# A change to a kernel

A Trainium2 kernel in raw Bass. Each change is traced through the code before it is run; then its result is given, and at the end why.

## The inputs

From the reference program:

~~~python
D_MODEL = 1024
BATCH = 1
SEQ = 512
DEPTH = 1
DEC_BATCH = 1
DEC_SEQ = 64
PAST_LEN = 512
CHUNK = 64
Q_BLOCK = 128
EPS = 1e-6
SSM_HEADS = 16
SSM_HEAD_DIM = 64
SSM_INNER = SSM_HEADS * SSM_HEAD_DIM
SSM_GROUPS = 2
SSM_STATE = 128
CONV_W = 4
CONV_DIM = SSM_INNER + 2 * SSM_GROUPS * SSM_STATE
SB_HEADS = 8
SB_HEAD_DIM = 64
SB_INNER = SB_HEADS * SB_HEAD_DIM
MEM_LEN = 256
MEM_HEADS = 4
MEM_HEAD_DIM = D_MODEL // MEM_HEADS
MOE_GROUPS = 4
EXPERTS_PER_GROUP = 4
N_EXPERTS = MOE_GROUPS * EXPERTS_PER_GROUP
TOP_K_INNER = 2
D_FF_EXPERT = 512
IN_SIZES = (SSM_INNER, CONV_DIM, SSM_HEADS, SB_INNER, SB_INNER, SB_INNER, D_MODEL, D_MODEL)
IN_COLS = sum(IN_SIZES)
kernel_name = "hybrid_ssd_stickbreak_hmoe_stream_step"
~~~

The reference program's inputs, by name, type and shape:

~~~text
x_prompt: float32 [1, 512, 1024]
x_sample: float32 [1, 64, 1024]
cache_sb_k: float32 [1, 1, 512, 8, 64]
cache_sb_v: float32 [1, 1, 512, 8, 64]
state_ssm: float32 [1, 1, 16, 64, 128]
state_conv: float32 [1, 1, 3, 1536]
cache_mem_k: float32 [1, 1, 256, 4, 256]
cache_mem_v: float32 [1, 1, 256, 4, 256]
mem_prompt: float32 [1, 256, 1024]
norm_mix: float32 [1, 1024]
w_in: float32 [1, 1024, 6160]
conv_w: float32 [1, 4, 1536]
conv_b: float32 [1, 1536]
dt_bias: float32 [1, 16]
a_log: float32 [1, 16]
d_skip: float32 [1, 16]
ssm_norm: float32 [1, 1024]
w_ssm_br: float32 [1, 1024, 1024]
w_sb_br: float32 [1, 512, 1024]
w_out: float32 [1, 1024, 1024]
norm_mem_q: float32 [1, 1024]
norm_mem_kv: float32 [1, 1024]
w_mem_q: float32 [1, 1024, 1024]
w_mem_kv: float32 [1, 1024, 2048]
w_mem_o: float32 [1, 1024, 1024]
norm_ffn: float32 [1, 1024]
w_group_router: float32 [1, 1024, 4]
w_expert_router: float32 [1, 1024, 16]
w_gate_e: float32 [1, 16, 1024, 512]
w_up_e: float32 [1, 16, 1024, 512]
w_down_e: float32 [1, 16, 512, 1024]
norm_final: float32 [1024]
~~~

## The kernel

This version passes the check below. Parts that the changes do not touch are left out, as marked.

~~~python
from contextlib import ExitStack
import numpy as np
import concourse.bass as bass
from concourse import mybir
F32 = mybir.dt.float32
F32R = mybir.dt.float32r
U32 = mybir.dt.uint32
BF16 = mybir.dt.bfloat16
ACT = mybir.ActivationFunctionType
ALU = mybir.AluOpType
AX = mybir.AxisListType
P = 128
# ... lines 13 to 19 left out
NH, HD, NS = 16, 64, 128
# ... lines 21 to 23 left out
CONV_C = 12
EPS = 1e-6
TS = NC_ * P
# ... lines 27 to 51 left out
    def view(self, *shape):
        return shaped(self.flat(int(np.prod(shape))), shape)
# ... lines 54 to 72 left out
def bc(ap, shape):
    return ap.to_broadcast(list(shape))
def encoder_step(nc, I, O):
    ctx = ExitStack()
    with ctx:
# ... lines 78 to 83 left out
        A = Arena(nc, WORDS)
        r32 = A.rounded
        ps = ctx.enter_context(nc.psum_tensor("ps", [P, 8 * 512], F32))
        bank = lambda b, n=1: ps[:, b * 512:(b + n) * 512]
# ... lines 88 to 98 left out
        IDENT = A.view(P)
# ... lines 100 to 108 left out
        DP = A.view(8)
# ... lines 110 to 132 left out
        mix = A.mark()
        VEC = A.view(P)
        CTXR = A.view(P)
        KR = A.view(NC_, 512)
        VR = A.view(NC_, 512)
        PVR = A.view(4, 512)
        QT = A.view(4, T)
        KTA = A.view(4, 9 * P)
        att = A.mark()
        XS = A.view(NC_, D)
        MR = A.view(2, D)
        A.back(att + NC_ * D)
        PKR = A.view(4, 512)
        A.back(att)
        ZSB = [A.view(1280) for _ in range(3)]
        LB = [A.view(1280) for _ in range(2)]
        A.back(mix)
        XC = A.view(CONV_C, TS)
        ZS = A.view(KD, T)
        ssd = A.mark()
        XR = [A.view(584) for _ in range(3)]
        CV = [A.view(580) for _ in range(2)]
        UD, AD = A.view(T), A.view(T)
        TAIL = A.view(2, 3, CONV_C)
        TAILR = A.view(2, P)
        DTA, RST = A.view(TS), A.view(TS)
        ssd2 = A.mark()
# ... lines 160 to 166 stand in the diff
        A.back(ssd2)
        DTT, CUM = (A.view(TS) for _ in range(2))
        SELP = A.view(NH, HD)
        CE.append(SELP.rearrange("p h q -> p (h q)").rearrange("p (h t) -> p h t", t=P))
        DIAG = A.view(NC_, NH)
        CR, DR, TE, CD, WRW = (A.view(NC_, NH) for _ in range(5))
        H0R = HO = A.view(8, P)
        A.back(base)
        XD = [A.view(512) for _ in range(2)]
# ... lines 176 to 182 stand in the diff
        GS = [A.view(T) for _ in range(2)]
        GB = [A.view(T) for _ in range(2)]
        assert A.at <= mix + CONV_C * TS
        A.back(mix)
        RB = A.view(T)
        SQT = [A.view(T) for _ in range(2)]
        A.back(ssd)
        MGH, MGH_F, MGH_END = A.guarded(KD, T)
        ZSH = A.view(KD, T)
        M1 = [A.view(T)]
        A.back(base)
        YSBTH = A.view(4, T)
        M1.append(A.view(T))
        A.back(mix)
        A.back(mix - 4 * T)
        OT, OT_F, OT_END = A.guarded(KD, T)
        HTH2 = OT
        QM, OTH_F, OTH_END = A.guarded(KD, T)
        OTH = QM
        MKV = A.view(2, 2 * D)
        MC = A.view(2, 2, D)
        late = A.mark()
        KM = A.view(2, KD, ML)
        MTH = A.view(KD, ML)
        A.back(late + 2 * KD * ML)
        PX = [A.view(ML) for _ in range(2)]
        PT = [A.view(2, T) for _ in range(2)]
# ... lines 210 to 312 left out
            parts, width = tiles[n]
            return width * sum(src.shape[1] for _, src in parts)
        def tile_view(buf, n):
            return buf[:, 0:tile_words(n)].rearrange("p (k n) -> p k n", n=tiles[n][1])
        def w_hi(n):
            return r32(tile_view(HI[n % NHI] if n < W_MO + 2 else HI_MO[n - W_MO - 2], n))
        def w_lo(n):
            return r32(tile_view(RAW[n % NRAW], n))
        def split_high(act, n):
            if NHI <= n < W_MO + 2:
                act.wait_ge(*retire[n - NHI])
            act.wait_ge(ring_loaded[n % NRAW], landed[n])
            nc.scalar.copy(w_hi(n), tile_view(RAW[n % NRAW], n)).then_inc(wh_ready, 1)
        def split_low(dve, n):
            dve.wait_ge(wh_ready, n + 1)
            raw = tile_view(RAW[n % NRAW], n)
            nc.vector.tensor_tensor(r32(raw), raw, w_hi(n), ALU.subtract).then_inc(wl_ready, 1)
        A_HT, A_YSB, A_ZS, A_MG, A_MT, A_HT2, A_OT = 0, 5, 6, 14, 22, 23, 28
        def act_high(hi, src):
            nc.scalar.copy(r32(hi), src).then_inc(ah_ready, 1)
        def act_low(dve, count, src, hi):
            dve.wait_ge(ah_ready, count)
            nc.vector.tensor_tensor(r32(src), src, r32(hi), ALU.subtract).then_inc(al_ready, 1)
        xb_psum, xr_ready, conv_done, xc_ready = (sem(n) for n in ("xb_psum", "xr_ready", "conv_done", "xc_ready"))
        zt_psum, zt_ready = sem("zt_psum"), sem("zt_ready")
        dt_psum = sem("dt_psum")
        dve_dt, act_dt = sem("dve_dt"), sem("act_dt")
        pads = sem("pads")
# ... lines 341 to 350 stand in the diff
        (gs_psum, gb_psum, br_psum, sb_psum, gs_ready, gb_ready, m1_done, m2_done, mg_ready) = (
            sem(n) for n in ("gs_psum", "gb_psum", "br_psum", "sb_psum", "gs_ready", "gb_ready", "m1_done",
                             "m2_done", "mg_ready"))
        wo_psum, x1_ready = sem("wo_psum"), sem("x1_ready")
        mkv_psum, mkv_rows, km_psum, km_ready = (sem(n) for n in ("mkv_psum", "mkv_rows", "km_psum", "km_ready"))
        Q_MEM = 4
        (ms_psum, nm_ready, px_ready, rr_ready, pn_ready, pt_psum, pt_ready, ot_psum, ot_ready) = (
            sem(n) for n in ("ms_psum", "nm_ready", "px_ready", "rr_ready", "pn_ready", "pt_psum", "pt_ready",
                             "ot_psum", "ot_ready"))
        mo_psum, x2_ready = sem("mo_psum"), sem("x2_ready")
        retire = {}
        for first, count, psum, groups in ((W_K, 4, kv_psum, NC_), (W_Q, 2, q_psum, 2), (W_X, 6, xb_psum, 2),
                                           (W_Z, 4, zt_psum, 2), (W_DT, 1, dt_psum, 1), (W_O, 4, wo_psum, NC_),
                                           (W_KV, 8, mkv_psum, 2), (W_MQ, 4, q_psum, 2), (W_MO, 4, mo_psum, NC_)):
            for j in range(count):
                retire[first + j] = (psum, groups * (j + 1) + (Q_MEM if first == W_MQ else 0))
        for c in range(KD):
            retire[W_M + 2 * c] = (gb_psum, c + 1)
            retire[W_M + 2 * c + 1] = (sb_psum, c + 1)
        conv_step = sem("conv_step")
        wr_loaded, hn_stored = sem("wr_loaded"), sem("hn_stored")
        lg_psum, route, route_exp, pos_psum, g_ready, g_psum = (
            sem(n) for n in ("lg_psum", "route", "route_exp", "pos_psum", "g_ready", "g_psum"))
        route_const, idx_ready, gains_loaded = sem("route_const"), sem("idx_ready"), sem("gains_loaded")
        mring_loaded = [sem(f"mring_loaded{i}") for i in range(NMRAW)]
        xg_loaded = [sem(f"xg_loaded{i}") for i in range(NXG)]
        y_stored = [sem(f"y_stored{i}") for i in range(2)]
# ... lines 378 to 395 left out
        def norm_stat(i, src, n, scratch):
            sl = slice(i, i + 1)
# ... lines 398 to 402 left out
        def norm_scale(dve, i, src, n, dst, reused):
# ... lines 404 to 406 left out
            nc.vector.tensor_scalar(dst, src, RI[:n, i:i + 1], None, ALU.mult).then_inc(xn_ready, 1)
        def norm_banks(i, b0):
            return bank(b0 + 2 * (i % 2), 2).rearrange("p (c n) -> p c n", c=KD)
        def norm_turn(pe, i, src, n, b0):
# ... lines 411 to 413 left out
            for c in range(KD):
                last = nc.tensor.transpose(norm_banks(i, b0)[:, c, 0:n], src[:, c * P:(c + 1) * P], IDENT[:n, :n])
            last.then_inc(tp_psum, 1)
        def norm_gain(dve, i, gain, n, b0, dst):
            dve.wait_ge(tp_psum, i + 1)
            nc.vector.tensor_tensor(dst, norm_banks(i, b0)[:, :, 0:n], bc(gain.unsqueeze(2), [P, KD, n]),
                                    ALU.mult).then_inc(ht_ready, 1)
# ... lines 421 to 439 left out
        def one_hot(dve, e, buf):
            nc.vector.tensor_tensor(buf, bc(IOTA.unsqueeze(1), [P, NC_, P]),
                                    bc(POSB[:, :, e:e + 1], [P, NC_, P]), ALU.is_equal).then_inc(g_ready, 1)
        def row_index(dve, e0, e1):
            slots = bank(7)[:, 5 * e0:5 * e1].rearrange("p (e n) -> p e n", n=5)
            go(dve, nc.vector.tensor_copy(TMP2[:, 0, e0:e1], slots[:, :, 0]))
            nc.vector.scalar_tensor_tensor(out=IDX.bitcast(U32)[:, e0:e1], in0=TMP2[:, 0, e0:e1], scalar=float(P),
                                           in1=slots[:, :, 1], op0=ALU.mult, op1=ALU.add).then_inc(idx_ready, 1)
        def route_dve(dve):
            v = nc.vector
            b3 = lambda a: bc(a.unsqueeze(2), [P, NC_, 4])
            g4 = lambda a: a.rearrange("p c (g k) -> p c g k", g=4)
            of_k = lambda a: bc(a.unsqueeze(2), [P, NC_, 4, 4])
            of_g = lambda a: bc(a.unsqueeze(3), [P, NC_, 4, 4])
# ... lines 454 to 456 left out
            def first_largest(eq, oh):
                go(dve, v.tensor_tensor(eq, eq, bc(W4.unsqueeze(1), [P, NC_, 4]), ALU.mult))
# ... lines 459 to 463 left out
            go(dve, v.tensor_tensor(g4(S1), g4(le), of_g(OHG), ALU.mult))
            go(dve, v.tensor_reduce(LSEL, S1.rearrange("p c (g k) -> p c k g", g=4), AX.X, ALU.add))
# ... lines 466 to 468 left out
            go(dve, v.scalar_tensor_tensor(out=L2, in0=OH1, scalar=-BIG, in1=LSEL, op0=ALU.mult, op1=ALU.add))
# ... lines 470 to 472 left out
            go(dve, v.tensor_tensor(EQ, OH1, OH2, ALU.add))
            go(dve, v.tensor_tensor(g4(MK), of_k(EQ), of_g(OHG), ALU.mult))
# ... lines 475 to 482 left out
            go(dve, v.scalar_tensor_tensor(out=POSM, in0=pos, scalar=1.0, in1=MK, op0=ALU.add, op1=ALU.mult))
            go(dve, v.tensor_scalar(POSB, POSM, -1.0, float(P), ALU.add, ALU.min))
# ... lines 485 to 492 left out
        def gate_columns(dve):
            v = nc.vector
            g4 = lambda a: a.rearrange("p c (g k) -> p c g k", g=4)
            of_g = lambda a: bc(a.unsqueeze(3), [P, NC_, 4, 4])
            for s_, oh in ((S1, OH1), (S2, OH2)):
                go(dve, v.tensor_tensor(g4(s_), bc(oh.unsqueeze(2), [P, NC_, 4, 4]), of_g(OHG), ALU.mult))
            dve.wait_ge(route_exp, 2)
            go(dve, v.tensor_reduce(SM, E4, AX.X, ALU.add))
            go(dve, v.reciprocal(PSEL, SM))
            go(dve, v.tensor_scalar(DEN, EX, 1.0, None, ALU.add))
            go(dve, v.reciprocal(GA, DEN))
            go(dve, v.tensor_tensor(GA, GA, PSEL, ALU.mult))
            go(dve, v.tensor_tensor(GB_, GA, EX, ALU.mult))
            b16 = lambda a: bc(a.unsqueeze(2), [P, NC_, NE])
            go(dve, v.tensor_tensor(DW, S1, b16(GA), ALU.mult))
            go(dve, v.tensor_tensor(TMP, S2, b16(GB_), ALU.mult))
            go(dve, v.tensor_tensor(DW, DW, TMP, ALU.add))
# ... lines 510 to 514 left out
        def gates_out(dve, e0, e1):
# ... lines 516 to 518 left out
            go(dve, v.tensor_tensor(GATE2[:, e0:e1], GATE[:, e0:e1], slots[:, :, 3], ALU.add))
            v.tensor_tensor(GATE[:, e0:e1], GATE2[:, e0:e1], slots[:, :, 4], ALU.add).then_inc(idx_ready, 1)
# ... lines 521 to 527 left out
        def rows_step(dve):
# ... lines 529 to 531 left out
            go(dve, v.tensor_scalar(POSM, POSM, -1.0, None, ALU.add))
            go(dve, v.tensor_scalar(TMP2, POSP, float(P), None, ALU.is_ge))
            for j in range(2, NC_):
                go(dve, v.scalar_tensor_tensor(out=TMP2, in0=POSP, scalar=float(P * j), in1=TMP2, op0=ALU.is_ge, op1=ALU.add))
            go(dve, v.scalar_tensor_tensor(out=POSP, in0=TMP2, scalar=float((NE - 1) * P), in1=POSP, op0=ALU.mult, op1=ALU.add))
            go(dve, v.tensor_tensor(POSP, POSP, bc(ECAP.unsqueeze(1), [P, NC_, NE]), ALU.add))
            for s_, r, i in ((S1, R1F, 0), (S2, R2F, 1)):
                go(dve, v.tensor_tensor(TMP, POSP, s_, ALU.mult))
                go(dve, v.tensor_reduce(r, TMP, AX.X, ALU.add))
# ... lines 541 to 610 left out
        def expert_high(act, t):
# ... lines 612 to 616 left out
            nc.scalar.copy(e_hi(t), e_raw(t)).then_inc(wh_ready, 1)
# ... lines 618 to 644 left out
        def turn_tokens(src):
            rows = src.rearrange("t (p k) -> t k p", k=KD)
            for c in range(KD):
                last = nc.tensor.transpose(bank(0, 2)[:, c * P:(c + 1) * P], rows[:, c, :], IDENT)
# ... lines 649 to 653 left out
        def turn_hidden(he):
            rows = he.rearrange("t (p k) -> t k p", k=4)
            for c in range(4):
                last = nc.tensor.transpose(bank(4)[:, c * P:(c + 1) * P], rows[:, c, :], IDENT)
# ... lines 658 to 758 left out
        def experts_dve(dve):
# ... lines 760 to 769 left out
            for e in range(NE):
# ... lines 771 to 781 left out
                nc.vector.tensor_tensor(HE, bank(3), SG, ALU.mult).then_inc(he_ready, 1)
# ... lines 783 to 846 left out
        def overflow_dve(e, j):
            dve = nc.vector
            dve.tensor_scalar(PC.unsqueeze(2), POSM[:, :, bass.ds(e, 1)], -float(P * j), None, ALU.add).then_inc(g_ready, 1)
            dve.tensor_copy(TWO.unsqueeze(2), TW[:, :, bass.ds(e, 1), :]).then_inc(g_ready, 1)
            dve.wait_ge(g_ready, NE + nth(e, j, 3) - 1)
            dve.tensor_tensor(GM[0], bc(IOTA.unsqueeze(1), [P, NC_, P]), bc(PC.unsqueeze(2), [P, NC_, P]),
# ... lines 853 to 856 left out
            dve.tensor_tensor(GATEO[:, 0:1], SLOTO[:, 2:3], SLOTO[:, 3:4], ALU.add).then_inc(idx_ready, 1)
            dve.wait_ge(idx_ready, 12 + nth(e, j, 4))
            dve.tensor_tensor(GATEO[:, 1:2], GATEO[:, 0:1], SLOTO[:, 4:5], ALU.add).then_inc(idx_ready, 1)
            dve.scalar_tensor_tensor(out=IDXO.bitcast(U32), in0=SLOTO[:, 0:1], scalar=float(P), in1=SLOTO[:, 1:2],
                                     op0=ALU.mult, op1=ALU.add).then_inc(idx_ready, 1)
# ... lines 862 to 865 left out
            dve.tensor_tensor(HE, bank(3), SG, ALU.mult).then_inc(he_ready, 1)
# ... lines 867 to 939 left out
        def moe_dve(dve):
# ... lines 941 to 944 left out
            def finish(m):
                n = CH[m][1]
                dve.wait_ge(ri_ready, N_F + m + 1)
                nc.vector.scalar_tensor_tensor(out=X[:n, m, :], in0=X[:n, m, :], scalar=RI[:n, 17 + m:18 + m], in1=NF[:n, :],
                                               op0=ALU.mult, op1=ALU.mult).then_inc(fin_ready, 1)
            for m, (_, n) in enumerate(CH):
                dve.wait_ge(fin_loaded[m % 2], 32 * (m // 2 + 1))
                nc.vector.tensor_tensor(X[:n, m, :], X[:n, m, :], XG[2 * (m % 2)][:n, :], ALU.add).then_inc(y1_sum, 1)
                dve.wait_ge(y1_sum, m + 1)
                nc.vector.tensor_tensor(X[:n, m, :], X[:n, m, :], XG[2 * (m % 2) + 1][:n, :], ALU.add).then_inc(x3_ready, 1)
# ... lines 955 to 964 left out
        def _(sp):
# ... lines 966 to 989 left out
            sp.dma_start(H0R, I["state_ssm"][0, 0].rearrange("h q n -> (h q) n").rearrange("(b p) n -> p b n", p=P)
# ... lines 991 to 1007 left out
        def _(pool):
            for m in (IDENT, ):
# ... lines 1010 to 1015 left out
            for m, op, step, cm in ((IDENT, ALU.not_equal, -1, 1), (TSUF, ALU.is_ge, -1, 1),
                                    (TINC, ALU.is_ge, 1, -1), (TSTR, ALU.is_gt, 1, -1)):
                pool.affine_select(out=m, in_=m, compare_op=op, fill=1.0 if m is IDENT else 0.0, base=0,
# ... lines 1019 to 1029 left out
                if u < SBH:
                    for kc in range(4):
                        v = buf[:, OFF[kc]:OFF[kc] + P]
                        last = pool.affine_select(out=v, in_=v, compare_op=ALU.is_gt, fill=0.0, base=0,
                                                  pattern=[[1, P]], channel_multiplier=-1)
                else:
                    v = buf[:, 1024:1280].rearrange("p (h t) -> p h t", h=4)
                    last = pool.affine_select(out=v, in_=v, compare_op=ALU.is_gt, fill=0.0, base=0,
                                              pattern=[[0, 4], [1, LS]], channel_multiplier=-1)
                last.then_inc(done, 1)
            for u in range(U_ + 1):
                if u < U_:
                    pool.wait_ge(sp_raw, u + 1)
                    mask(u, LB[u % 2], sp_ready)
                if u >= 1:
                    pool.wait_ge(w_raw, u)
                    mask(u - 1, ZSB[(u - 1) % 3], w_ready)
            pool.wait_ge(ysb_ready, 5)
            pool.wait_ge(out_stored, 16 * KV_STORES)
            nc.gpsimd.memset(XC[:, :, T:TS], 0.0).then_inc(pads, 1)
            for s, name in ((0, "conv_prompt"), (1, "conv_sample")):
                pool.wait_ge(tail_rows, s + 1)
                out_dma(pool, O[name][0, 0].rearrange("j (c p) -> (j c) p", p=P), TAILR[0:36, s, :])
            pool.wait_ge(out_stored, 16 * stored[0])
            pool.wait_ge(dve_dt, 7)
            nc.gpsimd.memset(HS[:, 0], 0.0).then_inc(pads, 1)
            for v in range(10):
                c, g = divmod(v, 2)
# ... lines 1058 to 1071 stand in the diff
            for t in range(4):
                pool.wait_ge(mkv_rows, 4 * (t + 1))
                name = ("mem_k_prompt", "mem_v_prompt")[t // 2]
                dst = O[name][0, 0].rearrange("(m p) h d -> p m (h d)", p=P)[:, :, 512 * (t % 2):512 * (t % 2) + 512]
                out_dma(pool, dst, MKV[:, :, 512 * t:512 * (t + 1)], late_stored)
            moe_pool(pool)
        def mem_out(act, h):
            for dc in range(2):
                act.wait_ge(ot_psum, 2 * h + dc + 1)
                nc.scalar.copy(OT[:, 2 * h + dc, :], bank(4 + 2 * dc, 2)[:, 0:T]).then_inc(ot_ready, 1)
                act.wait_ge(ot_ready, 2 * h + dc + 1)
                act_high(OTH[:, 2 * h + dc, :], OT[:, 2 * h + dc, :])
        def act_ht(i):
            t0, n = CH[i]
            nc.scalar.wait_ge(ht_ready, i + 1)
            act_high(HTH[:, :, t0:t0 + n], HT[:, :, t0:t0 + n])
        def cum_banks(v):
            return bank(1 if v % 2 == 0 else 4, 2).rearrange("p (h t) -> p h t", h=8)
        def exp_and_ln():
            nc.scalar.preload_act_table_set("natural_log_exp_and_others")
        @block.scalar
        def _(act):
            for name, r in (("norm_mix", 0), ("norm_mem_kv", 8), ("ssm_norm", 16), ("norm_mem_q", 24), ("norm_ffn", 32),
                            ("conv_b", 40)):
                v = I[name][0].rearrange("(r p) -> r p", p=P)
                act.dma_start(VEC[r:r + v.shape[0], :], v).then_inc(vec_loaded, 16)
            act.dma_start(VEC[52:100, :], I["conv_w"][0].rearrange("j (c p) -> (j c) p", p=P)).then_inc(vec_loaded, 16)
            exp_and_ln()
# ... lines 1100 to 1111 left out
            for i in range(20):
# ... lines 1113 to 1115 left out
                nc.scalar.copy((KR, VR)[t // 2][:n, m, 256 * (t % 2):256 * (t % 2) + 256], bank(4 + i % 4)[:n, 0:256]).then_inc(kv_rows, 1)
# ... lines 1117 to 1120 left out
            for b in range(9):
                act.wait_ge(kt_psum, b + 1)
                nc.scalar.copy(KTA[:, :, b * P:(b + 1) * P],
# ... lines 1124 to 1140 left out
            for i in range(CONV_C + 1):
                if i < CONV_C:
# ... lines 1143 to 1147 left out
                    nc.scalar.copy(XR[i % 3][:, 3:3 + h], b[:, 0:h])
                    nc.scalar.copy(XR[i % 3][:, 3 + h:515], b[:, 512:512 + LP - h])
                    nc.scalar.copy(XR[i % 3][:, 518:582], b[:, 512 + LP - h:512 + h]).then_inc(xr_ready, 1)
                    if i % 2:
                        split_high(act, W_X + 2 + i // 2)
                if i >= 1:
                    j = i - 1
                    act.wait_ge(conv_done, j + 1)
                    nc.scalar.activation(XC[:, j, 0:LP], CV[j % 2][:, 0:512], ACT.Silu)
                    nc.scalar.activation(XC[:, j, LP:T], CV[j % 2][:, 515:579], ACT.Silu).then_inc(xc_ready, 1)
            for i in range(KD):
                act.wait_ge(zt_psum, i + 1)
                nc.scalar.activation(halves(ZS[:, i, :]), pair(2 * (i % 2)), ACT.Silu).then_inc(zt_ready, 1)
                if i % 2:
                    split_high(act, W_Z + 2 + i // 2)
            exp_and_ln()
            act.wait_ge(dve_dt, 1)
            nc.scalar.activation(AD[0:NH, :], UD[0:NH, :], ACT.Abs).then_inc(act_dt, 1)
            act.wait_ge(act_dt, 1)
            nc.scalar.activation(AD[0:NH, :], AD[0:NH, :], ACT.Exp, scale=-1.0).then_inc(act_dt, 1)
            act.wait_ge(act_dt, 2)
            nc.scalar.activation(AD[0:NH, :], AD[0:NH, :], ACT.Ln, bias=1.0).then_inc(act_dt, 1)
            nc.scalar.activation(HCOL[0:NH, 3:4], HCOL[0:NH, 1:2], ACT.Exp).then_inc(act_dt, 1)
            split_high(act, W_M + 1)
            act.wait_ge(pre_dve, 4)
            nc.scalar.activation(TE, TE, ACT.Exp).then_inc(pre_act, 1)
            act.wait_ge(pre_psum, 2)
# ... lines 1175 to 1180 stand in the diff
                b = cum_banks(v)
                nc.scalar.activation(CE[v % 2], b, ACT.Exp).then_inc(ec_ready, 1)
                for h in range(8):
                    last = nc.scalar.activation(SEG[v % 2][:, h, :], b[:, h, :], ACT.Relu, scale=-1.0,
                                                bias=CR[:, c, 8 * g + h:8 * g + h + 1])
                last.then_inc(seg_done, 1)
                act.wait_ge(seg_done, v + 1)
                nc.scalar.activation(SEG[v % 2], SEG[v % 2], ACT.Exp, scale=-1.0).then_inc(e_ready, 1)
            for i in range(KD):
                act.wait_ge(yz_done, 10)
                if i >= 2:
                    act.wait_ge(ssq_psum, i - 1)
                nc.scalar.activation(SQT[i % 2], ZS[:, i, :], ACT.Square).then_inc(sq_ready, 1)
            act.wait_ge(ssq_psum, KD)
            nc.scalar.activation(RB, bank(0, 2)[:, 0:T], ACT.Ln, scale=1.0 / D, bias=CST[:, 0:1]).then_inc(rb_ln, 1)
            act.wait_ge(rb_ln, 1)
            nc.scalar.activation(RB, RB, ACT.Exp, scale=-0.5).then_inc(rb_ready, 1)
            act.wait_ge(intra_psum, 10)
            act_high(YSBTH, YSBT)
            act.wait_ge(out_stored, 16 * MIX_STORES)
            for i in range(KD):
                act.wait_ge(yn_ready, i + 1)
                act_high(ZSH[:, i, :], ZS[:, i, :])
            for c in range(KD):
                act.wait_ge(gs_psum, c + 1)
                if c >= 2:
                    act.wait_ge(m1_done, c - 1)
# ... lines 1208 to 1221 left out
            for t in range(8):
                for m in range(2):
                    act.wait_ge(mkv_psum, 2 * t + m + 1)
                    nc.scalar.copy(MKV[:, m, 256 * t:256 * (t + 1)], bank((2 * t + m) % 4)[:, 0:256]).then_inc(mkv_rows, 1)
# ... lines 1226 to 1257 left out
        def _(dve):
# ... lines 1259 to 1299 left out
            for i in range(4):
                dve.wait_ge(q_psum, i + 1)
                nc.vector.tensor_scalar(halves(QT[:, i, :]), pair(2 * (i % 2)), HD ** -0.5, None,
                                        ALU.mult).then_inc(q_ready, 1)
# ... lines 1304 to 1316 left out
            for u in range(U_ + 2):
                if u < U_:
# ... lines 1319 to 1324 left out
                    nc.vector.scalar_tensor_tensor(out=LB[u % 2], in0=ZSB[u % 3], scalar=0.0, in1=LB[u % 2],
                                                   op0=ALU.max, op1=ALU.add).then_inc(sp_raw, 1)
# ... lines 1327 to 1335 left out
            nc.vector.tensor_copy(SELP[0:NH], bc(IDENT[0:NH, 0:NH].unsqueeze(2), [NH, NH, HD])).then_inc(vec_ready, 1)
            for i in range(CONV_C):
# ... lines 1338 to 1341 left out
                nc.vector.tensor_copy(xr[:, 515:518].unsqueeze(2), ctxv).then_inc(conv_step, 1)
                dve.wait_ge(xr_ready, i + 1)
                dve.wait_ge(conv_step, 4 * i + 1)
                nc.vector.tensor_copy(TAIL[:, 0, :, i:i + 1], xr[:, 512:515].unsqueeze(2))
                nc.vector.tensor_copy(TAIL[:, 1, :, i:i + 1], xr[:, 579:582].unsqueeze(2))
                nc.vector.tensor_scalar(cv[:, 0:579], xr[:, 0:579], CW[:, 0, i:i + 1], CB[:, i:i + 1],
                                        ALU.mult, ALU.add).then_inc(conv_step, 1)
                for j in range(1, 4):
                    dve.wait_ge(conv_step, 4 * i + 1 + j)
                    o = nc.vector.scalar_tensor_tensor(out=cv[:, 0:579], in0=xr[:, j:j + 579],
                                                       scalar=CW[:, j, i:i + 1], in1=cv[:, 0:579],
                                                       op0=ALU.mult, op1=ALU.add)
# ... lines 1354 to 1359 left out
            nc.vector.tensor_copy(DP, bank(7)[:, 240:248]).then_inc(vec_ready, 1)
# ... lines 1361 to 1364 left out
            nc.vector.tensor_scalar(halves(UD[0:NH, :]), pair(0, NH), HCOL[0:NH, 0:1], None, ALU.add).then_inc(dve_dt, 1)
# ... lines 1366 to 1369 left out
            dve.wait_ge(act_dt, 3)
            nc.vector.scalar_tensor_tensor(out=DTT[0:NH, 0:T], in0=UD[0:NH, :], scalar=0.0, in1=AD[0:NH, :],
                                           op0=ALU.max, op1=ALU.add).then_inc(dve_dt, 1)
            dve.wait_ge(act_dt, 4)
            dve.wait_ge(dve_dt, 4)
            nc.vector.tensor_scalar(DTA[0:NH, :], DTT[0:NH, :], HCOL[0:NH, 3:4], -1.0, ALU.mult, ALU.mult).then_inc(dve_dt, 1)
            dve.wait_ge(dve_dt, 5)
            nc.vector.tensor_tensor_scan(CUM[0:NH, :], RST[0:NH, :], DTA[0:NH, :], 0.0, ALU.mult, ALU.add).then_inc(dve_dt, 1)
            dve.wait_ge(dve_dt, 6)
            last_cum = CUM[0:NH, :].rearrange("p (c t) -> p c t", t=P)[:, :, P - 1:P]
            nc.vector.tensor_tensor(DIAG[0:NH], bc(IDENT[0:NH, 0:NH].unsqueeze(1), [NH, NC_, NH]),
                                    bc(last_cum, [NH, NC_, NH]), ALU.mult).then_inc(dve_dt, 1)
            dve.wait_ge(pre_psum, 2)
            p7 = lambda a: bank(7)[:, a:a + 80].rearrange("p (c h) -> p c h", c=NC_)
            nc.vector.tensor_copy(CR, p7(0)).then_inc(pre_dve, 1)
            nc.vector.tensor_copy(DR, p7(80)).then_inc(pre_dve, 1)
            dve.wait_ge(pre_psum, 1)
            dve.wait_ge(pads, 2)
            nc.vector.tensor_copy(HS[:, 1], bank(1, 2).rearrange("p (g n) -> p g n", g=2)).then_inc(pre_dve, 1)
            dve.wait_ge(pre_dve, 3)
            nc.vector.tensor_tensor(TE, p7(160), CR, ALU.subtract).then_inc(pre_dve, 1)
            dve.wait_ge(pre_act, 2)
            nc.vector.tensor_tensor(WRW, DR, TE, ALU.mult).then_inc(pre_dve, 1)
            dve.wait_ge(pre_dve, 5)
            def xdt(v):
                c, g = divmod(v, 2)
                dve.wait_ge(ssd_tr, v + 1)
# ... lines 1397 to 1403 stand in the diff
                    last = nc.vector.tensor_tensor(dst[v % 2].rearrange("p (h q) -> p h q", h=8), xr,
                                                   bc(w[:, c, 8 * g:8 * g + 8].unsqueeze(2), [P, 8, HD]), ALU.mult)
                last.then_inc(sx_done, 1)
            xdt(0)
            for v in range(10):
                c, g = divmod(v, 2)
                sq = 0 if c < 4 else 1
                dve.wait_ge(e_ready, v + 1)
                dve.wait_ge(sx_done, v + 1)
                nc.vector.tensor_tensor(SEG[v % 2], SEG[v % 2], bc(CBM[v % 2].unsqueeze(1), [P, 8, P]),
                                        ALU.mult).then_inc(m_ready, 1)
                if v < 9:
# ... lines 1416 to 1436 stand in the diff
                    dve.wait_ge(out_stored, 16 * (KV_STORES + 3))
                nc.vector.tensor_copy(HO, bank(1, 2).rearrange("p (b n) -> p b n", b=8)).then_inc(so_rows, 1)
            dve.wait_ge(rb_ready, 1)
            dve.wait_ge(yz_done, 10)
            nc.vector.memset(r32(MG_END).bitcast(F32), 0.0)
            nc.vector.memset(r32(MGH_END).bitcast(F32), 0.0)
            for i in range(KD):
                nc.vector.scalar_tensor_tensor(out=ZS[:, i, :], in0=ZS[:, i, :], scalar=G_SSM[:, i:i + 1], in1=RB,
                                               op0=ALU.mult, op1=ALU.mult).then_inc(yn_ready, 1)
            act_low(dve, A_YSB + 1, YSBT, YSBTH)
            for i in range(KD):
                act_low(dve, A_ZS + i + 1, ZS[:, i, :], ZSH[:, i, :])
            for c in range(KD):
                split_low(dve, W_M + 2 * c + 2)
                dve.wait_ge(br_psum, c + 1)
                dve.wait_ge(gs_ready, c + 1)
                nc.vector.tensor_tensor(halves(M1[c % 2]), pair(4), halves(GS[c % 2]), ALU.mult).then_inc(m1_done, 1)
                dve.wait_ge(sb_psum, c + 1)
                dve.wait_ge(gb_ready, c + 1)
                nc.vector.tensor_tensor(halves(MG[:, c, :]), pair(6), halves(GB[c % 2]), ALU.mult).then_inc(m2_done, 1)
                dve.wait_ge(m1_done, c + 1)
                dve.wait_ge(m2_done, c + 1)
                nc.vector.tensor_tensor(MG[:, c, :], MG[:, c, :], M1[c % 2], ALU.add).then_inc(mg_ready, 1)
                if c < KD - 1:
                    split_low(dve, W_M + 2 * c + 3)
                act_low(dve, A_MG + c + 1, MG[:, c, :], MGH[:, c, :])
            def add_rows(psum, done, split):
                for i in range(4 * NC_):
# ... lines 1465 to 1470 left out
                    nc.vector.tensor_tensor(xv, xv, bank(i % 4)[:n, 0:256], ALU.add).then_inc(done, 1)
# ... lines 1472 to 1509 left out
            for a in range(20):
# ... lines 1511 to 1520 left out
                nc.vector.tensor_scalar(PX[a % 2][:n, :], PX[a % 2][:n, :], RR[:n, a:a + 1], None, ALU.mult).then_inc(pn_ready, 1)
# ... lines 1522 to 1526 left out
            def ffn_scale(m):
# ... lines 1528 to 1531 left out
                nc.vector.scalar_tensor_tensor(out=XNR[:n, m, :], in0=X[:n, m, :], scalar=RI[:n, N_I + m:N_I + m + 1],
                                               in1=GF[:n, :], op0=ALU.mult, op1=ALU.mult).then_inc(xn_ready, 1)
# ... lines 1534 to 1537 left out
            for m, (_, n) in enumerate(CH):
                for t in range(4):
                    dve.wait_ge(mo_psum, 4 * m + t + 1)
                    xv = X[:n, m, 256 * t:256 * (t + 1)]
                    nc.vector.tensor_tensor(xv, xv, bank((4 * m + t) % 3)[:n, 0:256], ALU.add).then_inc(x2_ready, 1)
# ... lines 1543 to 1557 left out
        def tproj(b, n, c, high, low, nk=KD, k0=0):
            for h in range(2):
                t = slice(h * (T // 2), (h + 1) * (T // 2))
# ... lines 1561 to 1568 left out
        def _(pe):
# ... lines 1570 to 1574 left out
            nc.tensor.transpose(bank(7)[:, 0:100], VEC[0:100, :], IDENT[0:100, 0:100]).then_inc(vec_psum, 1)
# ... lines 1576 to 1578 left out
            nc.tensor.transpose(bank(6)[:, 128:164], CTXR[0:36, :], IDENT[0:36, 0:36]).then_inc(vec_psum, 1)
# ... lines 1580 to 1605 left out
            for b in range(9):
# ... lines 1607 to 1609 left out
                for h in range(4):
                    last = nc.tensor.transpose(bank(4 + b % 4)[:, h * P:(h + 1) * P], rows[:, h * P:(h + 1) * P], IDENT)
                last.then_inc(kt_psum, 1)
            def scores(u):
# ... lines 1614 to 1618 left out
                if u < SBH:
                    hp, lo = divmod(u, 2)
                    r = slice(64 * lo, 64 * lo + 64)
# ... lines 1622 to 1625 left out
                else:
                    for kc in range(5):
                        for j in range(4):
                            hp, lo = j, u - SBH
                            r = slice(64 * lo, 64 * lo + 64)
# ... lines 1631 to 1646 left out
            def values(u):
# ... lines 1648 to 1652 left out
                if u < SBH:
                    r = slice(64 * (u % 2), 64 * (u % 2) + 64)
                    for kc in range(4):
                        o, n = keycols(u, kc)
                        last = nc.tensor.matmul(bank(6 + g % 2)[r, kc * P:LP], VR[:, kc, u * HD:(u + 1) * HD], w[:, o:o + n],
                                                start=(kc == 0), stop=(kc == 3))
                else:
                    for j in range(4):
                        h = 2 * j + u - SBH
                        r = slice(64 * (h % 2), 64 * (h % 2) + 64)
                        for kc in range(5):
                            vv = PVR[:, kc, h * HD:(h + 1) * HD] if kc < 4 else VR[:, 4, h * HD:(h + 1) * HD]
# ... lines 1665 to 1700 left out
            for s in range(2):
                nc.tensor.transpose(bank(6)[0:36, P * s:P * (s + 1)], TAIL[:, s].rearrange("p j c -> p (j c)"),
                                    IDENT).then_inc(dp_psum, 1)
            pe.wait_ge(wl_ready, W_DT + 1)
            pe.wait_ge(zt_ready, 7)
            tproj(0, W_DT, 0, HTH, HT).then_inc(dt_psum, 1)
            pe.wait_ge(state_loaded, 16)
            pe.wait_ge(dve_dt, 1)
            pe.wait_ge(zt_ready, 8)
            for b in range(8):
                last = nc.tensor.transpose(bank(1, 2)[:, b * P:(b + 1) * P], H0R[:, b, :], IDENT)
            last.then_inc(pre_psum, 1)
            pe.wait_ge(dve_dt, 7)
            pe.wait_ge(vec_ready, 4)
            for c in range(NC_):
                nc.tensor.transpose(bank(7)[:, 16 * c:16 * c + 16], CUM[0:NH, c * P:(c + 1) * P], IDENT[0:NH, 0:NH])
                nc.tensor.transpose(bank(7)[:, 80 + 16 * c:96 + 16 * c], DTT[0:NH, c * P:(c + 1) * P], IDENT[0:NH, 0:NH])
            nc.tensor.matmul(bank(7)[:, 160:240], ONES[0:NH, :], DIAG[0:NH].rearrange("p c h -> p (c h)"),
                             start=True, stop=True).then_inc(pre_psum, 1)
            pe.wait_ge(pre_dve, 4)
            pe.wait_ge(pre_act, 2)
            pe.wait_ge(xc_ready, CONV_C)
            pe.wait_ge(act_dt, 4)
            pe.wait_ge(pads, 2)
            pe.wait_ge(tail_rows, 2)
            def ssd_first(v):
                c, g = divmod(v, 2)
# ... lines 1728 to 1733 stand in the diff
                nc.tensor.matmul(bank(0)[:, P:2 * P], XC[:, 8 + g, tk], XC[:, 10 + g, tk], start=True, stop=True).then_inc(ssd_tr, 1)
                if v >= 2:
                    pe.wait_ge(seg_done, v - 1)
                for h in range(8):
                    last = nc.tensor.matmul(cum_banks(v)[:, h, :], bc(IDENT[0:NH, 8 * g + h:8 * g + h + 1], [NH, P]), CUM[0:NH, tk],
                                            start=True, stop=True)
                last.then_inc(cumb_psum, 1)
# ... lines 1741 to 1760 stand in the diff
                                                start=False, stop=True)
                last.then_inc(intra_psum, 1)
            ssd_first(0)
            for v in range(10):
                if v + 1 < 10:
                    ssd_first(v + 1)
                ssd_second(v)
            pe.wait_ge(h_ready, 10)
            for s in range(2):
                if s:
                    pe.wait_ge(so_rows, 1)
                for b in range(8):
                    last = nc.tensor.transpose(bank(1, 2)[:, b * P:(b + 1) * P],
                                               HS[:, s].rearrange("p g n -> p (g n)")[:, b * P:(b + 1) * P], IDENT)
                last.then_inc(so_psum, 1)
            pe.wait_ge(so_rows, 2)
            pe.wait_ge(sx_done, 10)
            for i in range(KD):
                pe.wait_ge(sq_ready, i + 1)
                nc.tensor.matmul(bank(0), ONES, SQT[i % 2][:, 0:LP], start=(i == 0), stop=(i == KD - 1))
                nc.tensor.matmul(bank(1)[:, 0:LS], ONES, SQT[i % 2][:, LP:T], start=(i == 0), stop=(i == KD - 1)).then_inc(ssq_psum, 1)
            for c in range(KD):
                na, nb = W_M + 2 * c, W_M + 2 * c + 1
# ... lines 1784 to 1790 stand in the diff
                    pe.wait_ge(gs_ready, c)
                tproj(0, na, 0, HTH, HT).then_inc(gs_psum, 1)
                if c:
                    pe.wait_ge(gb_ready, c)
                tproj(2, na, 0, HTH, HT, k0=KD).then_inc(gb_psum, 1)
                if c:
                    pe.wait_ge(m1_done, c)
                else:
                    pe.wait_ge(al_ready, A_ZS + KD)
                pe.wait_ge(wl_ready, nb + 1)
                tproj(4, nb, 0, ZSH, ZS).then_inc(br_psum, 1)
                if c:
                    pe.wait_ge(m2_done, c)
                tproj(6, nb, 0, YSBTH, YSBT, nk=4, k0=KD).then_inc(sb_psum, 1)
            pe.wait_ge(al_ready, A_MG + KD)
            for i in range(4 * NC_):
                t, m = divmod(i, NC_)
                if m == 0:
                    pe.wait_ge(wl_ready, W_O + t + 1)
                if i >= 4:
                    pe.wait_ge(x1_ready, i - 3)
                rproj(i % 4, W_O + t, m, MGH_F, MG_F).then_inc(wo_psum, 1)
            pe.wait_ge(x1_ready, 4 * NC_)
            pe.wait_ge(al_ready, A_MT + 1)
            for i in range(16):
                t, m = divmod(i, 2)
                if m == 0:
# ... lines 1818 to 1828 left out
            for b in range(4):
# ... lines 1830 to 1833 left out
                for c in range(KD):
                    last = nc.tensor.transpose(bank(2 * (b % 2), 2)[:, c * P:(c + 1) * P], src[:, c * P:(c + 1) * P], IDENT)
# ... lines 1836 to 1869 left out
            for a in range(20):
# ... lines 1871 to 1876 left out
                for kc in range(2):
                    last = nc.tensor.transpose(bank(2 + a % 2)[:, kc * P:kc * P + n], PX[a % 2][:n, kc * P:(kc + 1) * P],
                                               IDENT[:n, :n])
# ... lines 1880 to 1904 left out
_OUTS = [("y_prompt", (1, LP, D)), ("y_sample", (1, LS, D)),
         ("sb_k_prompt", (1, 1, LP, SBH, 64)), ("sb_v_prompt", (1, 1, LP, SBH, 64)),
         ("ssm_prompt", (1, 1, NH, HD, NS)), ("conv_prompt", (1, 1, 3, CONV_C * P)),
         ("mem_k_prompt", (1, 1, ML, MH, MHD)), ("mem_v_prompt", (1, 1, ML, MH, MHD)),
         ("sb_k_sample", (1, 1, LS, SBH, 64)), ("sb_v_sample", (1, 1, LS, SBH, 64)),
         ("ssm_sample", (1, 1, NH, HD, NS)), ("conv_sample", (1, 1, 3, CONV_C * P))]
# ... lines 1911 to 1923 left out
~~~

## The check

Each version is built for the chip and then run in the instruction-level simulator with its race detector on. The run must end, and the outputs must be finite and agree with the reference within bounds. A version can fail by a data race, a semaphore race, a deadlock, NaN or inf, wrong values, a read of memory that it has not written, or a refusal by the build. The simulator fills memory that was never written with NaN and refuses most reads of bytes that still belong to an earlier tile.

## Change 1, to the kernel above

~~~diff
--- before.py
+++ after.py
@@ -160,7 +160,7 @@
         A.back(ssd)
         SEG = [A.view(8, P) for _ in range(2)]
         CE = [A.view(8, P)]
-        DX = A.view(4, P)
+        DD = [A.view(4, P)]
         assert A.at <= ssd + 3 * 584 + 2 * 580 + 2 * T
         HS = A.view(2, 2, 512)
         assert A.at <= ssd2
@@ -176,7 +176,7 @@
         XW = [A.view(512) for _ in range(2)]
         BROW = [A.view(P) for _ in range(2)]
         CBM = [A.view(P) for _ in range(2)]
-        YT = A.view(4, P)
+        DD.insert(0, A.view(4, P))
         assert A.at <= base + 3 * D
         A.back(mix)
         MG, MG_F, MG_END = A.guarded(KD, T)
@@ -341,10 +341,10 @@
         tail_rows = sem("tail_rows")
         pre_psum, pre_dve, pre_act = sem("pre_psum"), sem("pre_dve"), sem("pre_act")
         (ssd_tr, sx_done, cumb_psum, seg_done, e_ready, m_ready, ec_ready, ce_ready,
-         intra_psum, st_psum, h_dec, h_ready, dx_ready, t3_done, yz_done) = (
+         intra_psum, st_psum, h_dec, h_ready, dd_ready, b_rows, yz_done) = (
             sem(n) for n in ("ssd_tr", "sx_done", "cumb_psum", "seg_done", "e_ready", "m_ready", "ec_ready",
                              "ce_ready", "intra_psum", "st_psum", "h_dec",
-                             "h_ready", "dx_ready", "t3_done", "yz_done"))
+                             "h_ready", "dd_ready", "b_rows", "yz_done"))
         so_psum, so_rows = sem("so_psum"), sem("so_rows")
         sq_ready, ssq_psum, rb_ln, rb_ready, yn_ready = (
             sem(n) for n in ("sq_ready", "ssq_psum", "rb_ln", "rb_ready", "yn_ready"))
@@ -1058,14 +1058,22 @@
                 if v == 0:
                     pool.wait_ge(xc_ready, CONV_C)
                     pool.wait_ge(vec_ready, 4)
+                    for gg in range(2):
+                        nc.gpsimd.tensor_tensor(DD[gg], bc(IDENT.unsqueeze(1), [P, 4, P]),
+                                                bc(DP[:, 4 * gg:4 * gg + 4].unsqueeze(2), [P, 4, P]),
+                                                ALU.mult).then_inc(dd_ready, 1)
                 pool.wait_ge(ec_ready, v + 1)
                 nc.gpsimd.tensor_tensor(CE[v % 2], CE[v % 2], bc(XC[:, 10 + g, c * P:(c + 1) * P].unsqueeze(1), [P, 8, P]),
                                         ALU.mult).then_inc(ce_ready, 1)
-                if v >= 1:
-                    pool.wait_ge(t3_done, v)
-                nc.gpsimd.tensor_tensor(DX, XC[:, 4 * g:4 * g + 4, c * P:(c + 1) * P],
-                                        bc(DP[:, 4 * g:4 * g + 4].unsqueeze(2), [P, 4, P]),
-                                        ALU.mult).then_inc(dx_ready, 1)
+                if v == 0:
+                    pool.wait_ge(pre_dve, 5)
+                    pool.wait_ge(pre_act, 2)
+                pool.wait_ge(intra_psum, v + 1)
+                if v >= 2:
+                    pool.wait_ge(h_ready, v - 1)
+                hs = HS[:, 0 if c < 4 else 1, g, :].rearrange("p (h q) -> p h q", h=8)
+                nc.gpsimd.tensor_tensor(hs, hs, bc(CD[:, c, 8 * g:8 * g + 8].unsqueeze(2), [P, 8, HD]),
+                                        ALU.mult).then_inc(h_dec, 1)
             for s, name in ((0, "ssm_prompt"), (1, "ssm_sample")):
                 pool.wait_ge(so_rows, s + 1)
                 out_dma(pool, O[name][0, 0].rearrange("h q n -> (h q) n").rearrange("(b p) n -> p b n", p=P), HO)
@@ -1175,6 +1183,10 @@
             nc.scalar.activation(CD, bank(7)[:, 160:240].rearrange("p (c h) -> p c h", c=NC_), ACT.Exp).then_inc(pre_act, 1)
             for v in range(10):
                 c, g = divmod(v, 2)
+                act.wait_ge(ssd_tr, v + 1)
+                if v >= 2:
+                    act.wait_ge(st_psum, v - 1)
+                nc.scalar.copy(BROW[v % 2], bank(0)[:, 0:P]).then_inc(b_rows, 1)
                 act.wait_ge(cumb_psum, v + 1)
                 if v >= 2:
                     act.wait_ge(intra_psum, v - 1)
@@ -1397,7 +1409,6 @@
                 if v >= 2:
                     dve.wait_ge(st_psum, v - 1)
                     dve.wait_ge(intra_psum, v - 1)
-                nc.vector.tensor_copy(BROW[v % 2], bank(0)[:, 0:P])
                 nc.vector.tensor_tensor(CBM[v % 2], bank(0)[:, P:2 * P], TINC, ALU.mult)
                 xr = bank(7).rearrange("p (h q) -> p h q", h=8)
                 for dst, w in ((XD, DR), (XW, WRW)):
@@ -1416,21 +1427,14 @@
                     xdt(v + 1)
                 if v == 0:
                     split_low(dve, W_M + 1)
-                dve.wait_ge(intra_psum, v + 1)
-                dve.wait_ge(dx_ready, v + 1)
-                if v >= 1:
-                    dve.wait_ge(yz_done, v)
-                nc.vector.tensor_tensor(YT, bank(3).rearrange("p (j t) -> p j t", j=4), DX, ALU.add).then_inc(t3_done, 1)
-                hs = HS[:, sq, g, :].rearrange("p (h q) -> p h q", h=8)
-                nc.vector.tensor_tensor(hs, hs, bc(CD[:, c, 8 * g:8 * g + 8].unsqueeze(2), [P, 8, HD]),
-                                        ALU.mult).then_inc(h_dec, 1)
                 dve.wait_ge(st_psum, v + 1)
                 dve.wait_ge(h_dec, v + 1)
                 nc.vector.tensor_tensor(HS[:, sq, g, :], HS[:, sq, g, :], bank(6), ALU.add).then_inc(h_ready, 1)
-                dve.wait_ge(t3_done, v + 1)
+                dve.wait_ge(intra_psum, v + 1)
                 n = CH[c][1]
                 zv = ZS[:, 4 * g:4 * g + 4, c * P:c * P + n]
-                nc.vector.tensor_tensor(zv, zv, YT[:, :, 0:n], ALU.mult).then_inc(yz_done, 1)
+                nc.vector.tensor_tensor(zv, zv, bank(3).rearrange("p (j t) -> p j t", j=4)[:, :, 0:n],
+                                        ALU.mult).then_inc(yz_done, 1)
             for s in range(2):
                 dve.wait_ge(so_psum, s + 1)
                 if s:
@@ -1728,6 +1732,7 @@
                 tk = slice(c * P, (c + 1) * P)
                 if v >= 1:
                     pe.wait_ge(sx_done, v)
+                    pe.wait_ge(b_rows, v)
                 for j in range(4):
                     nc.tensor.transpose(bank(7)[:, j * P:(j + 1) * P], XC[:, 4 * g + j, tk], IDENT)
                 nc.tensor.transpose(bank(0)[:, 0:P], XC[:, 8 + g, tk], IDENT)
@@ -1741,20 +1746,25 @@
             def ssd_second(v):
                 c, g = divmod(v, 2)
                 sq = 0 if c < 4 else 1
+                tk = slice(c * P, (c + 1) * P)
                 pe.wait_ge(sx_done, v + 1)
+                pe.wait_ge(b_rows, v + 1)
                 if v >= 1:
                     pe.wait_ge(h_ready, v)
                 nc.tensor.matmul(bank(6), BROW[v % 2], XW[v % 2], start=True, stop=True).then_inc(st_psum, 1)
                 pe.wait_ge(ce_ready, v + 1)
                 pe.wait_ge(m_ready, v + 1)
                 if v >= 1:
-                    pe.wait_ge(t3_done, v)
+                    pe.wait_ge(yz_done, v)
+                else:
+                    pe.wait_ge(dd_ready, 2)
                 for j in range(4):
                     out = bank(3)[:, j * P:(j + 1) * P]
+                    nc.tensor.matmul(out, DD[g][:, j, :], XC[:, 4 * g + j, tk], start=True, stop=False)
                     for lo in range(2):
                         h = 2 * j + lo
                         nc.tensor.matmul(out[64 * lo:64 * lo + 64], HS[:, sq, g, h * HD:(h + 1) * HD], CE[v % 2][:, h, :],
-                                         start=True, stop=False)
+                                         start=False, stop=False)
                     for lo in range(2):
                         h = 2 * j + lo
                         last = nc.tensor.matmul(out[64 * lo:64 * lo + 64], XD[v % 2][:, h * HD:(h + 1) * HD], SEG[v % 2][:, h, :],
@@ -1784,7 +1794,7 @@
                 pe.wait_ge(wl_ready, na + 1)
                 if c == 0:
                     pe.wait_ge(rb_ln, 1)
-                    pe.wait_ge(t3_done, 10)
+                    pe.wait_ge(yz_done, 10)
                     pe.wait_ge(seg_done, 10)
                     pe.wait_ge(h_ready, 10)
                 else:
~~~

### Trace

1. Hunks in order.
 - Arena after `ssd`: `DX` (4,P) becomes `DD = [A.view(4, P)]`, same place and size.
 - Arena after `XW/BROW/CBM`: `YT` (4,P) becomes `DD.insert(0, ...)`, so DD[0] sits in the `base` region and DD[1] in the old DX bytes.
 - Semaphores: `dx_ready, t3_done` become `dd_ready, b_rows`.
 - Pool: builds DD[0..1] at v == 0, multiplies CE, then decays HS by CD after `intra_psum`, incrementing `h_dec`.
 - ScalarE: copies bank 0 columns 0:128 to BROW, incrementing `b_rows`.
 - VectorE: the BROW copy, the YT add and the decay go; the ZS product reads bank 3.
 - TensorE: waits on `b_rows`, a DD matmul opens each bank 3 column block, the HS matmuls get start=False, and bank 3 waits on `yz_done`.
 - Gates: `t3_done, 10` becomes `yz_done, 10`.

2. Names. `DX`, `YT`, `dx_ready` and `t3_done` have no use in the printed lines after the change. `sq` on VectorE is still defined and used. `DD[0]` is the view inserted first, `DD[1]` the one made after CE. Pool's loop `c, g = divmod(v, 2)` precedes the hunk, and `gg` does not overwrite g. Sizes do not change, so the asserts hold.

3. Is DD[0] safe to write at the time of v == 0? The old YT was first written after `intra_psum >= 1`; now Pool writes after `dve_dt >= 7`, `out_stored`, `xc_ready >= 12`, `vec_ready >= 4`. The region begins at `base` and the assert bounds it by `base + 3*D`. Words: XD 1024, XW 1024, BROW 256, CBM 256, so DD[0] is base+2560..3072. The earlier holder of these bytes matters. From `A.back(base)`, another set of views may start there: the mixing stage's layout from base is left out (lines 110 to 132). `ysb_ready >= 5`, waited by Pool, marks the end of the attention stage, and `out_stored` at 16*stored[0] the stores up to there. XD, XW on VectorE are first written after `ssd_tr >= 1`, which TensorE gates behind `xc_ready, 12`, `act_dt, 4`, `pads, 2` and `pre_dve, 4`. Pool has `dve_dt >= 7`: VectorE has passed the conv, and `dve_dt >= 1` follows dt_psum, itself after all x and z projections. A PE reader of base bytes would be earlier than dt_psum, since the dt matmul is issued after them and matmuls complete in program order. ScalarE readers of the old x/norm area precede the conv work. Nothing printed still reads there.

4. DD[1] lies at ssd + 2*1024 + 1024 = ssd+3072..3584. The old occupants: XR 1752, CV 1168 (to 2920), UD to 3496, AD beyond (T = 576). So DD[1] overlaps UD[152:576] and AD[0:88]. UD is read by `scalar_tensor_tensor(out=DTT...)` incrementing `dve_dt` to 4 or so, and `dve_dt >= 7` covers it and AD's reads there. ScalarE's AD writes end at act_dt 3, which that instruction waited for. ScalarE's `HCOL` op touches neither. HS zeroing at the same gate is by the same Pool. Closed by `pool.wait_ge(dve_dt, 7)`.

5. DD values: IDENT broadcast over 4 times DP[:, 4gg+j] broadcast over P, diagonal. matmul gives DD.T @ XC = DP[p]*XC[p,t], the former DX. DP is written with `vec_ready` 4, waited. IDENT in fp32, XC fp32, [P,P] stationary and [P,128] moving are legal; the neighbouring matmuls use plain fp32 as well. Pool reads SBUF only: CD, HS, CE, XC, DP, IDENT. Legal. The XC columns T:TS were zeroed under `pads`, which PE waits for. Is `tk` for c = 4 inside TS = 640? Yes, 512:640.

6. PSUM bits of bank 3. The DD matmul covers 128 partitions, columns j*128..+128, start=True: clears the whole bank's bits in four quadrants, then sets its own columns. Then HS matmuls for lo = 0, 1 accumulate with start=False on partitions 64lo..+64, and the XD ones accumulate with stop=True. Next j: start=True clears bits of j-1's finished columns, data stays. No group is open across j, since all five matmuls of one j precede the next j's opening. Does stop=True on the lo=0 half while the group was opened at 128 partitions trouble anything? `last_mm` has no observable effect on hardware, as the Trainium skill states in PSUM. Formerly two starts in different quadrants. Sound.

7. Row tiles: contraction is 128 partitions for DD, HS and XD; column tiles differ only. So no two row tiles collide.

8. Bank 3 readers. VectorE reads bank 3 after `intra_psum >= v+1`; PE writes v+1 after `yz_done >= v+1`: ssd_second(v) waits `yz_done, v`. For v = 0, `dd_ready, 2` and no yz wait; the last earlier bank 3 readers are the zt activations, passed by `zt_ready, 8`. For c=4, n=64: the read is [:, :, 0:64] with zv of shape [P,4,64]. Matches. DD visible to PE for v ≥ 1 through the same `dd_ready` wait at v = 0.

9. Bank 0: ScalarE now reads columns 0:128 while VectorE reads columns 128:256 for CBM, both released by `ssd_tr >= v+1`. These are the same bank and all four quadrants. Do any waits order them? ScalarE: `ssd_tr, v+1`, `st_psum, v-1`, copy, inc b_rows. VectorE in xdt: `ssd_tr, v+1`, `st_psum, v-1`, `intra_psum, v-1`, then CBM, with no wait on `b_rows`; ScalarE has none on sx_done. For v = 0, ScalarE comes there after the CD activation (pre_act 2); VectorE after `pre_dve, 5`. ssd_first(0) needs pre_dve 4, pre_act 2, so both can be parked on ssd_tr when it rises, and both start together. VectorE may be doing WRW before, but a small op; TensorE's four transposes, another and a matmul take longer than it. So at v = 0 both reads begin within a few ns of the same increment. The Trainium skill, PSUM page, says ScalarE-read with VectorE-read on one bank × quadrant raises `PSUM_COLLISION`, reads included, disjoint columns included, on 20/20 executes. The check counts a bank conflict as a race if its detector follows this rule.

10. Is the same pattern present in the passing code, to show whether the detector flags two reads? Bank 7: ScalarE's `CD` reads bank 7 160:240 after `pre_psum, 2`; VectorE's `CR` copy reads bank 7 after `pre_psum, 2`. Neither waits for the other: ScalarE reaches it after `pre_dve, 4` (TE exp waits it), and that comes after CR, DR and TE's p7 reads. So those are ordered. Cumulative banks 1,2/4,5 are read by ScalarE only. In the gates, GS reads bank 0-1 and VectorE 4-7, separate. So the passing code keeps ScalarE and VectorE apart at bank 7 through `pre_dve, 4`, and gives no example of unordered reads in one bank.

11. BROW write and reuse. BROW[v%2] write at v ≥ 2 waits `st_psum, v-1`, i.e. st matmul v-2 done. PE's read waits `b_rows, v+1`. PE's next bank 0 write waits `sx_done, v` and `b_rows, v`. First BROW write is after ssd_tr 1. Fine.

12. Deadlock. ScalarE v waits st_psum v-1, from ssd_second(v-2), which precedes ssd_first(v). Pool decay v waits `intra_psum, v+1`, and before it ce_ready v is posted. ssd_second(v) needs h_ready v, which needs h_dec v, after intra v: backward only. Pool's CE v+1 comes after decay v; VectorE in iteration v waits h_dec v+1 then yz. No cycle.

13. HS hazards. Decay v starts after intra_psum v+1, so the HS read of v is finished; `h_ready, v-1` for v ≥ 2 covers the add of v-2, the same slot g. For c = 4, HS[:,1] comes from pre_dve 3, waited as pre_dve 5; HS[:,0] from Pool's own memset. Is that memset ordered with Pool's own decay? `intra_psum` passes through PE's `pads, 2`. CD by pre_act 2. Closed. CE on Pool unchanged.

14. Weighing. Values, waits and space close. One pair stays open: `nc.scalar.copy(BROW...bank(0)[:, 0:P])` and `nc.vector.tensor_tensor(CBM..., bank(0)[:, P:2*P], TINC...)`, unordered in every trip and released by the same increment. It is met at v = 0. The forecast is a PSUM bank conflict; the doubt is whether the detector counts two reads.

Verdict before the run: it fails with a data race (chance of passing: 30 in 100).

### Result

The version failed with a data race.

~~~text
PsumBankConflict: PSUM bank conflict (core 0): Activation READ(ps) and the earlier DVE READ(ps) both use PSUM bank 0, partitions 0-31, and nothing orders them: the earlier instruction is DVE instruction #187 and engine Activation is only synchronized with DVE instructions through #185.
Prior Instruction I-3345 : DVE TensorTensor wait:S[ssd_tr]>=1 out=[dt.float32@buf89_137_set:[[128, 128], [1, 128]]] in=[dt.float32@ps_set+128:[[4096, 128], [1, 128]], dt.float32@buf6_54_set:[[128, 128], [1, 128]]] op=AluOpType.mult 
Current Instruction I-1706 : ACT TensorCopy wait:S[ssd_tr]>=1 out=[dt.float32@buf87_135_set:[[128, 128], [1, 128]]] in=[dt.float32@ps_set:[[4096, 128], [1, 128]]]  update:S[b_rows]++1
~~~

## Trying a fix

Step 9 found this. At `ssd_tr` >= 1, I-1706 is the BROW copy and I-3345, DVE #187, the CBM product, both in bank 0; Activation knows DVE only through #185. `xdt` must await `b_rows` first; PE's `sx_done` wait already orders the next copy behind CBM.

~~~diff
--- before.py
+++ after.py
@@ -1410,4 +1410,5 @@
                     dve.wait_ge(st_psum, v - 1)
                     dve.wait_ge(intra_psum, v - 1)
+                dve.wait_ge(b_rows, v + 1)
                 nc.vector.tensor_tensor(CBM[v % 2], bank(0)[:, P:2 * P], TINC, ALU.mult)
                 xr = bank(7).rearrange("p (h q) -> p h q", h=8)
~~~

Each copy now ends before its CBM read, and `ssd_first(v + 1)` waits for `sx_done` before bank 0 changes, so both directions close. No cycle appears: the copy needs `ssd_tr` and `st_psum`, which `xdt` awaits already. Counts and space stay as they were. The remaining risk is a second fault the stop hid, likeliest in the bytes under DD[0], whose earlier holders rest on left-out lines, or in bank 3 accumulation. Chance of passing: 85 in 100.

The patched version passed the check.

The run confirms that the copy and the CBM product were the fault and that the wait on `b_rows` cures it; the patched version was not run on a chip. The move to ScalarE stays. Given up is any overlap of the two bank 0 reads, and the XD and XW products, which read bank 7, wait behind the copy too. The order could also be set on ScalarE, with its copy waiting on `sx_done`.

## Why change 1 failed

The rule is that of the Trainium skill's PSUM page: two engines may not use one bank and quadrant at the same time, read against read included, and disjoint columns do not help; a breach raises `PSUM_COLLISION`. On a chip that error would therefore be expected whenever the two reads overlap; this kernel was not run on a chip.

Before the change VectorE made both reads, and the rule is between two engines, so no wait was needed between them. The move to ScalarE put the two reads on two engines, with nothing to order them.

The trace in hindsight. The forecast made before the change was run was right, and step 9 decided it. The result settles the doubt of steps 9 and 14: the detector counts two reads. Step 10 says "Cumulative banks 1,2/4,5 are read by ScalarE only"; false for banks 1 and 2, since VectorE reads them in `nc.vector.tensor_copy(HS[:, 1], bank(1, 2)...)`, ordered ahead of ScalarE's loop by `pre_dve` reaching 4, and later in the HO copies. By the step's own next sentence VectorE reads banks 4 and 5 too, in the gates. The step's "Neither waits for the other" is also false: ScalarE waits for `pre_dve` to reach 4, as the step goes on to say. Steps 3 and 10 rested partly on left-out lines: the earlier layout at `base`, and the gate reads on ScalarE. The patched version passed, so the check found no second fault behind the stop. Step 9's "within a few ns" is a guess at timing that the result did not need.

To carry over. When a read or a write of a PSUM bank moves to another engine, check that a wait, or a chain of waits, orders it against every other engine's reads and writes in that bank and quadrant; a shared releasing semaphore and disjoint columns do not.
